# A change to a kernel

A Trainium2 kernel in raw Bass. Each change is traced through the code before it is run; then its result is given, and at the end why.

## The inputs

From the reference program:

~~~python
D_MODEL = 1024
BATCH = 1
SEQ = 2048
DEPTH = 1
HEAD_DIM = 64
N_HEADS_A = 8
N_KV_A = 2
N_HEADS_B = 8
D_A = N_HEADS_A * HEAD_DIM
D_KV_A = N_KV_A * HEAD_DIM
D_B = N_HEADS_B * HEAD_DIM
D_MIX = D_A + D_B
D_IN = D_A + 2 * D_KV_A + 3 * D_B
D_FF = 4 * D_MODEL
D_PLE = 256
GRID_W = 64
ROPE_THETA = 10000.0
ROPE_HALF = HEAD_DIM // 2
Q_BLOCK = 128
DILATED_PATTERNS = ((128, 1), (512, 4), (2048, 16))
N_BUCKETS = 32
MAX_DISTANCE = 1024
EPS = 1e-6
NEG_BIG = -1e30
kernel_name = "hymba_axial_gqa_dilated_swa_encoder_layer"
_drawn_inputs = setup_inputs
def setup_inputs(seed: int = 0) -> dict:
    key = jax.random.key(seed)
    ks = jax.random.split(key, 20)
    nrm = lambda k, shape, scale: jax.random.normal(k, shape, jnp.float32) * scale
    gain = lambda k, shape: 1.0 + 0.05 * jax.random.normal(k, shape, jnp.float32)
    return {
        "x": nrm(ks[0], (BATCH, SEQ, D_MODEL), 1.0),
        "p": nrm(ks[1], (DEPTH, BATCH, SEQ, D_PLE), 1.0),
        "w_in": nrm(ks[2], (DEPTH, D_MODEL, D_IN), D_MODEL ** -0.5),
        "g_attn_pre": gain(ks[3], (DEPTH, D_MODEL)),
        "g_q": gain(ks[4], (DEPTH, HEAD_DIM)),
        "g_k": gain(ks[5], (DEPTH, HEAD_DIM)),
        "g_out_a": gain(ks[6], (DEPTH, D_A)),
        "g_out_b": gain(ks[7], (DEPTH, D_B)),
        "w_out": nrm(ks[8], (DEPTH, D_MIX, D_MODEL), D_MIX ** -0.5),
        "g_attn_post": gain(ks[9], (DEPTH, D_MODEL)),
        "rel_bias": nrm(ks[10], (N_BUCKETS, N_HEADS_B), 0.5),
        "g_mlp_pre": gain(ks[11], (DEPTH, D_MODEL)),
        "w_ff1": nrm(ks[12], (DEPTH, D_MODEL, D_FF), D_MODEL ** -0.5),
        "w_ff2": nrm(ks[13], (DEPTH, D_FF, D_MODEL), D_FF ** -0.5),
        "g_mlp_post": gain(ks[14], (DEPTH, D_MODEL)),
        "g_ple": gain(ks[15], (DEPTH, D_MODEL)),
        "w_ple_gate": nrm(ks[16], (DEPTH, D_MODEL, D_MODEL), D_MODEL ** -0.5),
        "w_ple_proj": nrm(ks[17], (DEPTH, D_PLE, D_MODEL), D_PLE ** -0.5),
    }
def setup_inputs(seed=0):
    import zlib
    import numpy as np
    out = dict(_drawn_inputs(seed))
    spreads = {}
    factors = {'g_ple': 23.875}
    for name, (base, spread) in spreads.items():
        noise = np.random.default_rng([zlib.crc32(name.encode()), seed]).standard_normal(out[name].shape)
        drawn = base * np.exp(spread * noise) if base else spread * noise
        out[name] = __import__('jax').numpy.asarray(drawn.astype(out[name].dtype))
    for name, factor in factors.items():
        out[name] = (out[name] * factor).astype(out[name].dtype)
    return out
~~~

## The kernel

This version passes the check below. Parts that the changes do not touch are left out, as marked.

~~~python
import math
from contextlib import ExitStack
import numpy as np
import concourse.bass as bass
from concourse import mybir
from concourse.alu_op_type import AluOpType as ALU
F32 = mybir.dt.float32
F32R = mybir.dt.float32r
ACT = mybir.ActivationFunctionType
AXX = mybir.AxisListType.X
P = 128
D = 1024
S = 2048
HD = 64
NHA, NKV, NHB = 8, 2, 8
# ... lines 16 to 21 left out
RES = 4
SUB = S // RES
PAD = 16
EPS = 1e-6
NEG = -1e30
BANK = 512
# ... lines 28 to 32 left out
OWN_W = 7 * P
TABLE_W = OWN_W + 7 * (P + 2 * PAD)
# ... lines 35 to 37 left out
class Kit:
    def __init__(self, nc, ctx, phase):
        self.nc, self.ctx, self.phase = nc, ctx, phase
    def sb(self, name, shape, dt=F32, side=None):
        return self.ctx.enter_context(self.nc.sbuf_tensor(f"{self.phase}_{name}", shape, dt, side=side))
    def banks(self, n=8):
        return [self.ctx.enter_context(self.nc.psum_tensor(f"{self.phase}_bank{i}", [P, BANK], F32)) for i in range(n)]
    def sem(self, name):
        return self.ctx.enter_context(self.nc.semaphore(f"{self.phase}_{name}"))
    def sems(self, name, n):
        return [self.sem(f"{name}{i}") for i in range(n)]
class HeadInputs:
    NU = S // P
    VT = NU + RES * RES
    QK_DMAS, V_DMAS = 4, 1 + 2 * RES * (RES - 1)
# ... lines 53 to 57 left out
        self.v_in = k.sb("v_in", [P, self.VT, HD])
        self.t_near = k.sb("t_near", [P, TABLE_W - OWN_W])
        self.t_own = [k.sb(f"t_own{u}", [P, 7 * P]) for u in range(2)]
        self.qk_dma, self.v_dma, self.t_dma = k.sem("qk_dma"), k.sem("v_dma"), k.sem("t_dma")
# ... lines 62 to 66 left out
    def load_v(self, sp, h):
        v_in, vB = self.v_in, self.scr["vB"]
# ... lines 69 to 127 left out
def project_phase(nc, x, w_in, g_pre, g_q, g_k, rope, ident_d, rel_bias, onehot, scr, step, ident, first):
# ... lines 129 to 141 left out
    with ExitStack() as ctx:
# ... lines 143 to 170 left out
        bank = k.banks()
# ... lines 172 to 336 left out
        def _(act):
# ... lines 338 to 352 left out
            with act.Fori(0, NBLK // 2) as it:
                for u in range(2):
                    b = it * 2 + u
                    for i in range(NCH):
# ... lines 357 to 359 left out
                        if i in SQRT_AT:
# ... lines 361 to 363 left out
                            act.activation(hs[:, which, 3, :, 0:n], hs[:, which, 2, :, 0:n], ACT.Sqrt,
                                           scale=(1.0 / HD, 1.0)[which]).then_inc(head_rstd, 1)
                        if i == NCH - 1 or GROUP_OF[i + 1] != g:
                            for t in range(TT):
# ... lines 368 to 381 left out
                                else:
                                    m = g - 1
                                    act.wait_ge(st_out[t], b * 64 + 16 + 16 * m)
                                    act.activation(st[:, t, :], acc[t][:], ACT.Copy,
                                                   scale=HD ** -0.5 if g == 2 else 1.0).then_inc(evicted, 1)
# ... lines 387 to 392 left out
                        if i in BIAS_AT:
# ... lines 394 to 398 left out
                            act.sem_inc(step, 1)
# ... lines 400 to 402 left out
        def _(ve):
            def normed(nb, t):
                ve.wait_ge(ssq_done, nb * TT + t + 1)
                a, z = t % 2, t % 2 + 1
                ve.tensor_scalar(ms[:, a:z], ssq[:, a:z], 1.0 / D, EPS, ALU.mult, ALU.add).then_inc(var_step, 1)
                ve.wait_ge(var_step, nb * TT + t + 1)
                ve.reciprocal(rec[:, a:z], ms[:, a:z]).then_inc(rec_done, 1)
# ... lines 410 to 412 left out
                ve.scalar_tensor_tensor(out=xn[:, a, :], in0=x_t[:, t, :], scalar=rstd[:, a:z], in1=g_row[:],
                                        op0=ALU.mult, op1=ALU.mult).then_inc(xn_done, 1)
            def lo_part(nb, t, par):
                for half in range(2):
                    at = (slice(None), slice(4 * half, 4 * half + 4), slice(t * P, (t + 1) * P))
                    ve.wait_ge(hi_done, (nb * TT + t) * 2 + half + 1)
                    ve.tensor_tensor(xT[par][1][at], tp[half][:].rearrange("p (k n) -> p k n", k=4),
                                     xT[par][0][at].bitcast(F32), ALU.subtract).then_inc(lo_done, 1)
            def head_rstds(b, which):
                n = (NHA, NKV)[which]
                for t in range(TT):
                    ve.wait_ge(evicted, b * (NG * TT) + TT + TT * which + t + 1)
                    ve.tensor_reduce(hs[:, which, 0, t, 0:n], sq[:, t, 0:n * HD].rearrange("p (h d) -> p h d", h=n),
                                     AXX, ALU.add).then_inc(head_step, 1)
# ... lines 427 to 431 left out
                ve.reciprocal(hs[:, which, 2, :, 0:n], hs[:, which, 1, :, 0:n]).then_inc(head_rec, 1)
            def gained_tables(b, which):
# ... lines 434 to 441 left out
                ve.tensor_tensor(table_g[:, which, :, HD + half:2 * HD], rope_t[:, :, HD + half:2 * HD],
                                 g_h[:, 0:half].unsqueeze(1).broadcast_to([P, TT, half]), ALU.mult).then_inc(table_ready, 1)
            def rotated(b, which, t):
# ... lines 445 to 452 left out
                ve.tensor_tensor(y1, heads(src[:, t, :]), hs[:, which, 3, t, 0:n].unsqueeze(2).broadcast_to([P, n, HD]),
                                 ALU.mult).then_inc(rot_step, 1)
# ... lines 455 to 464 left out
                ve.tensor_tensor(o1[:, :, half:HD], y1[:, :, 0:half], sin[:, :, half:HD].broadcast_to([P, n, half]),
                                 ALU.mult).then_inc(rot_step, 1)
                ve.wait_ge(rot_step, done + 2)
                ve.tensor_tensor(y1, y1, cos, ALU.mult).then_inc(rot_step, 1)
                ve.wait_ge(rot_step, done + 3)
                ve.tensor_tensor(o1, o1, y1, ALU.add).then_inc(ko_ready if which else qo_ready, 1)
# ... lines 471 to 499 left out
def mixer_a_phase(nc, scr, step, ident, first, heads, w_ff2, w_late):
    NT = S // P
    G = NHA // NKV
    NC = 2 * G
    NR = 4
    with ExitStack() as ctx:
# ... lines 506 to 509 left out
        v_hl = k.sb("v_hl", [P, NT, NKV, 2 * HD], F32R)
# ... lines 511 to 513 left out
        oT = k.sb("oT", [P, 2, BANK])
# ... lines 515 to 520 left out
        scale = k.sb("scale", [P, 2, 2, G])
        den = k.sb("den", [P, 2, 2, G])
        dscaled = k.sb("dscaled", [P, 2, G])
        dsum = k.sb("dsum", [P, G])
        rden = k.sb("rden", [P, G])
# ... lines 526 to 528 left out
        out_acc = [ctx.enter_context(nc.psum_tensor(f"mixa_out_acc{i}", [P, BANK], F32)) for i in range(2)]
        turn_banks = [turned[0][:], turned[1][:]] + [score[:, i * BANK:(i + 1) * BANK] for i in range(2, 4)]
        NKB = NT // 4
        k_in, q_dma, v_dma = first.k_in, first.q_dma, k.sem("v_dma")
        wt_in, wt_done, wt_out = k.sem("wt_in"), k.sem("wt_done"), k.sem("wt_out")
        kt_done, kt_hi, kt_lo = k.sem("kt_done"), k.sem("kt_hi"), k.sem("kt_lo")
        v_hi, v_lo = k.sem("v_hi"), k.sem("v_lo")
# ... lines 536 to 539 left out
        o_done, fold_done, half_done, y_done = (k.sem(n) for n in ("o_done", "fold_done", "half_done", "y_done"))
        y_out = k.sems("y_out", 2)
        rows_out = k.sem("rows_out")
        set_done = k.sem("set_done")
# ... lines 544 to 553 left out
        def _(sp):
            sp.dma_start(v_raw[:], scr["vA"].rearrange("(j p) c -> p j c", p=P)).then_inc(v_dma, 16)
            sp.wait_ge(qt_done, 2)
            first.load_q(sp, slice(P, 2 * P))
            def store(g, row, count):
                sp.wait_ge(y_done, count)
# ... lines 560 to 611 left out
            sp.wait_ge(rows_out, 16 * NHB)
# ... lines 613 to 624 left out
        def _(pool):
            pool.memset(pT[0][:, 2:4, :].bitcast(F32), 0.0).then_inc(set_done, 1)
            pool.memset(pT[1][:, 2:4, :].bitcast(F32), 0.0).then_inc(set_done, 1)
            pool.memset(heads.v_in[:, heads.NU:, :], 0.0)
            pool.memset(factor[:], 0.0).then_inc(set_done, 1)
            pool.memset(y_half[:], 0.0).then_inc(set_done, 1)
# ... lines 631 to 637 left out
            pool.wait_ge(v_dma, 16)
            pool.tensor_scalar(v_hl[:, :, :, 0:HD], v_parts, 1.0, 0.0, ALU.mult, ALU.add).then_inc(v_hi, 1)
            pool.wait_ge(v_hi, 1)
            pool.tensor_tensor(v_hl[:, :, :, HD:2 * HD], v_parts, v_hl[:, :, :, 0:HD].bitcast(F32), ALU.subtract
                               ).then_inc(v_lo, 1)
            def merged(U, w):
                pool.wait_ge(exp_done, U * NC + NC)
                pool.wait_ge(row_done, U * 2 + 1)
                pool.tensor_tensor(below[:], nrow[:].unsqueeze(1).broadcast_to([P, 2, G]), nmax[:, w, :, :],
                                   ALU.subtract).then_inc(merge, 1)
                pool.wait_ge(scale_done, U + 1)
                pool.tensor_tensor(dscaled[:], den[:, w, :, :], scale[:, w, :, :], ALU.mult).then_inc(merge, 1)
                pool.wait_ge(merge, U * MERGE + 2)
                pool.tensor_tensor(dsum[:], dscaled[:, 0, :], dscaled[:, 1, :], ALU.add).then_inc(merge, 1)
                pool.wait_ge(row_done, U * 2 + 2)
                pool.tensor_tensor(factor[:, w, :, :], scale[:, w, :, :], rden[:].unsqueeze(1).broadcast_to([P, 2, G]),
                                   ALU.mult).then_inc(merge, 1)
            def summed(count, slot, stored, step_at):
                pool.wait_ge(half_done, count * 2)
                pool.tensor_tensor(y_half[:, 0, :], y_half[:, 0, :], y_half[:, 1, :], ALU.add).then_inc(merge, 1)
                parts = y_half[:, 0, :].rearrange("p (h a d) -> p h a d", h=G, a=2)
                pool.wait_ge(merge, step_at)
                pool.wait_ge(y_out[slot], stored)
                pool.tensor_tensor(y_st[:, slot, :].rearrange("p (h d) -> p h d", h=G), parts[:, :, 0, :],
                                   parts[:, :, 1, :], ALU.add).then_inc(y_done, 1)
            def query_split(V, g):
                pool.wait_ge(qt_raw, V + 1)
                pool.sem_inc(step, 1)
# ... lines 666 to 669 left out
                pool.tensor_tensor(lower, q_raw[HD:P, :], lower.bitcast(F32), ALU.subtract).then_inc(qt_lo, 1)
                pool.wait_ge(qt_lo, V * 2)
            def block_sums(n, w):
                b11, b12, b21, b22, both, other = block_of
                if w == 0:
                    pool.wait_ge(wt_in, n * 64 + 64)
                    pool.tensor_tensor(both, b11, b22, ALU.add).then_inc(wt_done, 1)
                    pool.tensor_tensor(other, b12, b22, ALU.subtract).then_inc(wt_done, 1)
                else:
                    pool.wait_ge(wt_done, n * 5 + 2)
                    pool.tensor_tensor(b12, b11, b12, ALU.add).then_inc(wt_done, 1)
                    pool.wait_ge(wt_done, n * 5 + 3)
                    pool.tensor_tensor(b11, b21, b11, ALU.subtract).then_inc(wt_done, 1)
                    pool.wait_ge(wt_done, n * 5 + 4)
                    pool.tensor_tensor(b21, b21, b22, ALU.add).then_inc(wt_done, 1)
            def unit(it, w):
                U = it * 2 + w
# ... lines 687 to 693 left out
            def split_late(m):
                pool.wait_ge(wt_in, m * 32 + (T_IN + 32))
                pool.wait_ge(wt_out, m * 32 + T_OUT)
                pool.sem_inc(step, 1)
                for i in range(2):
# ... lines 699 to 701 left out
                    pool.sem_inc(step, 1)
# ... lines 703 to 716 left out
        def _(pe):
# ... lines 718 to 737 left out
            def values(U, g, s):
                half = s // (NT // 2)
                pe.wait_ge(lo_done, U * NT + s + 3)
                if s == 0:
                    pe.wait_ge(half_done, U * 2 + 1)
                if s == NT // 2:
                    pe.wait_ge(qt_raw, U + 3)
                for part in range(2):
                    mm = pe.matmul(out_acc[half][:], v_hl[:, s, g, :], pT[part][:, s % NR, :],
                                   start=s % (NT // 2) == 0 and part == 0,
                                   stop=s % (NT // 2) == NT // 2 - 1 and part == 1)
                mm.then_inc(pv_done, 1)
            def fold_out(count, half):
                pe.wait_ge(o_done, count)
                for h in range(G):
                    mm = pe.transpose(out_acc[half][:, h * P:(h + 1) * P], oT[:, half, h * P:(h + 1) * P], ident[:])
                mm.then_inc(fold_done, 1)
# ... lines 755 to 757 left out
            def turn_keys(n):
# ... lines 759 to 763 left out
                for j in range(4):
                    mm = pe.transpose(turn_banks[n if n < NKB else n % 2][:, j * P:(j + 1) * P],
                                      k_raw[:, j0 + j, g * P:(g + 1) * P], ident[:])
# ... lines 767 to 782 left out
            pe.wait_ge(v_lo, 1)
            pe.wait_ge(set_done, 4)
            pe.wait_ge(qt_lo, 2)
            pe.matmul(out_acc[1][:], v_hl[:, NT - 3, 1, :], pT[0][:, 2, :], start=True, stop=False)
            with pe.Fori(0, NT) as it:
                for w in range(2):
                    U = it * 2 + w
                    for s in range(NT):
# ... lines 791 to 793 left out
                        for h in range(G):
                            mm = pe.transpose(turned[s % 2][:, h * P:(h + 1) * P], prob[w][:, h, s * P:(s + 1) * P],
                                              ident[:])
                        mm.then_inc(t_done, 1)
                        if s < 2:
                            values(U - 1, 1 - w, s + NT - 2)
                        else:
                            values(U, w, s - 2)
# ... lines 802 to 805 left out
                        if s == 6:
                            turn_queries(U + 2, w, out_acc[1])
                        if s == 12:
                            fold_out(U * 2 + 2, 0)
            values(2 * NT - 1, 1, NT - 2)
            values(2 * NT - 1, 1, NT - 1)
            fold_out(4 * NT + 1, 1)
        @block.scalar
        def _(act):
            def query_hi(V, g, bank):
                act.wait_ge(qt_done, V + 1)
                act.activation(qT[g][:].rearrange("p h n -> p (h n)"), bank[:], ACT.Copy).then_inc(qt_raw, 1)
            def query_out(V, bank):
                act.wait_ge(qt_done, V + 1)
                act.wait_ge(qt_lo, V * 2 - 2)
                act.activation(q_raw, bank[:], ACT.Copy).then_inc(qt_raw, 1)
            def exponential(V, par, c):
                half, h = c // G, c % G
                act.wait_ge(nm_done, V * NC + c + 1)
                act.activation(prob[par][:, h, half * 2 * BANK:(half + 1) * 2 * BANK],
                               score[:, 2 * (c % 2) * BANK:2 * (c % 2 + 1) * BANK], ACT.Exp,
                               bias=nmax[:, par, half, h:h + 1], accum_out=den[:, par, half, h:h + 1]
                               ).then_inc(exp_done, 1)
            def sums_out(U, half):
                act.wait_ge(pv_done, U * NT + (half + 1) * NT // 2 + 4)
                act.activation(oT[:, half, :], out_acc[half][:], ACT.Copy).then_inc(o_done, 1)
            query_hi(0, 0, out_acc[0])
            query_hi(1, 1, out_acc[1])
            def keys_hi(n):
                act.wait_ge(kt_done, n + 1)
                act.activation(kT[n // NKB][0][:, n % NKB * BANK:(n % NKB + 1) * BANK],
                               turn_banks[n if n < NKB else n % 2], ACT.Copy).then_inc(kt_hi, 1)
# ... lines 838 to 843 left out
            with act.Fori(0, NT) as it:
                for w in range(2):
                    U = it * 2 + w
                    for s in range(NT):
                        act.wait_ge(t_done, U * NT + s + 1)
                        act.wait_ge(pv_done, U * NT + s + 1)
                        act.activation(pT[0][:, s % NR, :], turned[s % 2][:], ACT.Copy).then_inc(hi_done, 1)
                        if s == 0:
                            exponential(U, w, NC - 1)
                        elif s % 2 == 0:
                            exponential(U + 1, 1 - w, s // 2 - 1)
                        if s == 3:
                            sums_out(U - 1, 1)
                            act.wait_ge(merge, U * MERGE + 1)
                            act.activation(scale[:, w, :, :], below[:], ACT.Exp).then_inc(scale_done, 1)
                        if s == 7:
                            query_out(U + 2, out_acc[1])
# ... lines 861 to 864 left out
        def _(ve):
            def query_lo(V, g, bank):
                ve.wait_ge(qt_raw, V + 1)
                lower = qT[g][HD:P, :, :].rearrange("p h n -> p (h n)")
                ve.tensor_tensor(lower, bank[HD:P, :], lower.bitcast(F32), ALU.subtract).then_inc(qt_lo, 1)
# ... lines 870 to 874 left out
            def output(count, slot, half):
                ve.wait_ge(fold_done, count)
                ve.tensor_tensor(y_half[:, half, :].rearrange("p (h d) -> p h d", h=G),
                                 out_acc[half][:].rearrange("p (h d) -> p h d", h=G),
                                 factor[:, slot, half, :].unsqueeze(2).broadcast_to([P, G, 2 * HD]), ALU.mult
                                 ).then_inc(half_done, 1)
            query_lo(0, 0, out_acc[0])
            query_lo(1, 1, out_acc[1])
            def keys_lo(n):
                at = slice(n % NKB * BANK, (n % NKB + 1) * BANK)
                ve.wait_ge(kt_hi, n + 1)
                ve.tensor_tensor(kT[n // NKB][1][:, at], turn_banks[n if n < NKB else n % 2],
                                 kT[n // NKB][0][:, at].bitcast(F32), ALU.subtract).then_inc(kt_lo, 1)
# ... lines 888 to 894 left out
            with ve.Fori(0, NT) as it:
                for w in range(2):
                    U = it * 2 + w
                    for s in range(NT):
                        ve.wait_ge(hi_done, U * NT + s + 1)
                        ve.tensor_tensor(pT[1][:, s % NR, :], turned[s % 2][:], pT[0][:, s % NR, :].bitcast(F32),
                                         ALU.subtract).then_inc(lo_done, 1)
# ... lines 902 to 906 left out
                        if s == 5:
                            output(U * 2 + 1, 1 - w, 1)
                            ve.wait_ge(merge, U * MERGE + 3)
                            ve.reciprocal(rden[:], dsum[:]).then_inc(row_done, 1)
                        if s == 13:
                            ve.wait_ge(merge, U * MERGE + 4)
                            ve.wait_ge(y_done, U + 1)
                            output(U * 2 + 2, w, 0)
            output(4 * NT + 1, 1, 1)
def mixer_b_phase(nc, scr, step, ident, heads, feed, consts):
    NU = 16
    NK = 8
    VT = heads.VT
    WIDE = P + 2 * PAD
    SW = S + 2 * PAD
    SLOTS = 4
    with ExitStack() as ctx:
        k = Kit(nc, ctx, "mixb")
        q_in, k_in, v_in, t_near, t_own = heads.q_in, heads.k_in, heads.v_in, heads.t_near, heads.t_own
        kT = [[k.sb(f"kT{u}{h}", [P, SW], F32R) for h in range(2)] for u in range(2)]
        qT = [k.sb(f"qT{u}", [P, S], F32R) for u in range(2)]
        v_hl = [k.sb(f"v_hl{u}", [P, VT, 2 * HD], F32R) for u in range(2)]
        t_oth = [k.sb(f"t_oth{u}", [P, 6, P]) for u in range(2)]
        t_end = [k.sb(f"t_end{u}", [P, 3, RES, P]) for u in range(2)]
        prob = k.sb("prob", [P, SLOTS, 2 * BANK])
        pT = k.sb("pT", [P, 2, NK, 2, P], F32R)
        pmax = k.sb("pmax", [P, SLOTS, 3])
        nmax = k.sb("nmax", [P, SLOTS])
# ... lines 935 to 941 stand in the diff
        out_acc = [ctx.enter_context(nc.psum_tensor(f"mixb_out_acc{i}", [P, BANK], F32)) for i in range(2)]
        set_done = k.sem("set_done")
        qk_dma, v_dma, t_dma = heads.qk_dma, heads.v_dma, heads.t_dma
        t_done_pool = k.sem("t_done_pool")
# ... lines 946 to 957 stand in the diff
        to_of = lambda m: slice(PAD * (m >= 4) + m % 4 * BANK, PAD * (m >= 4) + (m % 4 + 1) * BANK)
        first_tile = lambda n: int(n % RES in (0, RES - 1))
        first_own = lambda n: int(n % RES == RES - 1)
        @block.sync
        def _(sp):
# ... lines 963 to 969 stand in the diff
                sp.wait_ge(t_done_pool, h * T_COPIES + T_COPIES)
# ... lines 971 to 977 stand in the diff
            def one(h, par, nxt):
                store(h, 0)
                store(h, 1)
                load_next(h + 1, nxt)
                store(h, 2)
                store(h, 3)
                next_tables(h + 1, 1 - par, nxt)
            load_next(0, 1)
            next_tables(0, 0, 1)
            with sp.Fori(0, NHB // 2 - 1) as it:
                for u in range(2):
                    one(it * 2 + u, u, it * 2 + 2 + u)
            one(NHB - 2, 0, 0)
            feed.load_consts(sp, *consts)
            store(NHB - 1, 0)
            sp.wait_ge(y_out[0], 32 * NHB)
            sp.wait_ge(y_out[1], 32 * NHB - 16)
            for t in range(TT):
                feed.load_y(sp, scr, t)
            for c in range(1, 4):
                store(NHB - 1, c)
            for s in y_out:
                sp.wait_ge(s, 32 * NHB + 16)
# ... lines 1001 to 1003 left out
            sp.wait_ge(t_dma, 32 * (NHB + 1))
            sp.wait_ge(qk_dma, 16 * QK_DMAS * (NHB + 1))
            sp.wait_ge(v_dma, 16 * V_DMAS * (NHB + 1))
        @block.gpsimd
        def _(pool):
            for u in range(2):
                for h in range(2):
                    pool.memset(kT[u][h][:, 0:PAD].bitcast(F32), 0.0)
                    pool.memset(kT[u][h][:, PAD + S:SW].bitcast(F32), 0.0).then_inc(set_done, 1)
# ... lines 1013 to 1031 stand in the diff
                        v, to = 3 - r + x, x - (x > r)
                        a = near[:, v:v + z - x, 0:PAD]
                        both = bass.AP(a.tensor, a.offset, [[TABLE_W - OWN_W, P], [WIDE, z - x], [P + PAD, 2], [1, PAD]])
                        pool.tensor_copy(sided(1, r)[:, to:to + z - x, :, :], both).then_inc(t_done_pool, 1)
                        pool.tensor_copy(sided(0, r)[:, to:to + z - x, 1, :], near[:, v:v + z - x, PAD + P:WIDE]
                                         ).then_inc(t_done_pool, 1)
# ... lines 1038 to 1046 stand in the diff
                raw = raw_of(m)
# ... lines 1048 to 1094 stand in the diff
        @block.tensor
        def _(pe):
            def scores(N, par, n):
                r, b = n // RES, n % RES
                if not (isinstance(N, int) and N < 2):
                    pe.wait_ge(add_done, N * 3 - 3)
                sc = score[n % 2]
                q = qT[par][:, n * P:(n + 1) * P]
                for part in range(2):
                    kt = kT[par][part]
                    main = kt[:, PAD:PAD + S].rearrange("p (r m) -> p r m", r=RES)
                    own = first_own(n)
                    pe.matmul(sc[:, first_tile(n) * P:BANK], q, main[:, r, own * P:(own + RES - first_tile(n)) * P],
                              start=part == 0, stop=part == 1)
                at = BANK + PAD
                runs = [x for x in ((0, r), (r + 1, RES)) if x[1] > x[0]]
                for a, z in runs:
                    for part in range(2):
                        t = kT[par][part][:, a * SUB + b * P:a * SUB + b * P + WIDE]
                        wide = bass.AP(t.tensor, t.offset, [[SW, P], [SUB, z - a], [1, WIDE]])
                        mm = pe.matmul(sc[:, at:at + (z - a) * WIDE], q, wide, start=part == 0, stop=part == 1)
                    at += (z - a) * WIDE
                mm.then_inc(sc_done, 1)
            def turn(N, n):
                pe.wait_ge(exp_done, N + 1)
                for half in range(2):
                    if not (isinstance(N, int) and N == 0):
                        pe.wait_ge(lo_done, N * 2 + half - 1)
                    for j in range(0 if half else first_tile(n), 4):
                        c = 4 * half + j
                        mm = pe.transpose(turned[half][:, j * P:(j + 1) * P], prob[:, n % SLOTS, c * P:(c + 1) * P],
                                          ident[:])
                    mm.then_inc(t_done, 1)
            def values(N, h, par, n):
                r, b = n // RES, n % RES
                c0 = first_tile(n)
# ... lines 1131 to 1147 stand in the diff
            pe.wait_ge(set_done, 9)
            pe.wait_ge(pre_lo, 5)
# ... lines 1150 to 1156 stand in the diff
                    h = it * 2 + par
                    for n in range(NU):
                        N = h * NU + n
                        if n < NU - 2:
                            scores(N + 2, par, n + 2)
# ... lines 1162 to 1172 stand in the diff
            def first_hi(m):
# ... lines 1174 to 1180 stand in the diff
                act.activation(p, p, ACT.Exp, bias=nmax[:, n % SLOTS:n % SLOTS + 1],
                               accum_out=den[:, n % SLOTS:n % SLOTS + 1]).then_inc(exp_done, 1)
            def turned_hi(N, n):
                for half in range(2):
                    act.wait_ge(t_done, N * 2 + half + 1)
                    j = 0 if half else first_tile(n)
                    act.activation(pT[:, n % 2, 4 * half + j:4 * half + 4, 0, :],
                                   turned[half][:, j * P:].rearrange("p (c n) -> p c n", n=P), ACT.Copy
                                   ).then_inc(hi_done, 1)
# ... lines 1190 to 1195 stand in the diff
            exponential(0, 0)
            value_hi(0, 0)
            exponential(1, 1)
            turned_hi(0, 0)
            with act.Fori(0, NHB // 2) as it:
                for par in range(2):
                    h = it * 2 + par
                    for n in range(NU):
                        N = h * NU + n
# ... lines 1205 to 1210 stand in the diff
                m = FIRST_ORDER[n]
                ve.wait_ge(pre_hi, n + 1)
                if m < 4:
                    low = qT[0][HD:P, to_of(m)]
                    ve.tensor_tensor(low, raw_of(m)[HD:P, :], low.bitcast(F32), ALU.subtract).then_inc(pre_lo, 1)
                else:
# ... lines 1217 to 1225 stand in the diff
                sc, slot = score[n % 2], n % SLOTS
                c0, own = first_tile(n), first_own(n)
                wide = sc[:, BANK + PAD:2 * BANK - PAD].rearrange("p (x n) -> p x n", n=WIDE)
                e = sc[:, BANK:BANK + PAD]
                ends = bass.AP(e.tensor, e.offset, [[2 * BANK, P], [WIDE, RES], [1, 2 * PAD]])
                at_oth, at_end = BANK, BANK + 3 * P
                parts = ((prob[:, slot, c0 * P:BANK], sc[:, c0 * P:BANK],
                          t_own[par][:, (3 - b + own) * P:(7 - b + own - c0) * P]),
                         (prob[:, slot, at_oth:at_end].rearrange("p (x n) -> p x n", n=P), wide[:, :, PAD:PAD + P],
# ... lines 1235 to 1237 left out
                ve.wait_ge(sc_done, N + 1)
                ve.sem_inc(step, 1)
                for i, (to, of, table) in enumerate(parts):
                    ve.tensor_tensor_reduce(to, of, table, 1.0, -3.0e38, ALU.add, ALU.max,
                                            pmax[:, slot, i:i + 1]).then_inc(add_done, 1)
                ve.wait_ge(add_done, N * 3 + 3)
                ve.tensor_reduce(nmax[:, slot:slot + 1], pmax[:, slot, :], AXX, ALU.max, negate=True).then_inc(nm_done, 1)
            def turned_lo(N, n):
                for half in range(2):
                    j = 0 if half else first_tile(n)
                    at = pT[:, n % 2, 4 * half + j:4 * half + 4, :, :]
                    ve.wait_ge(hi_done, N * 2 + half + 1)
                    ve.tensor_tensor(at[:, :, 1, :], turned[half][:, j * P:].rearrange("p (c n) -> p c n", n=P),
                                     at[:, :, 0, :].bitcast(F32), ALU.subtract).then_inc(lo_done, 1)
# ... lines 1252 to 1262 stand in the diff
            ve.wait_ge(t_done_pool, T_COPIES)
            add_bias(0, 0, 0)
            add_bias(1, 0, 1)
            first_lo(6)
            first_lo(7)
            value_lo(0, 0)
            turned_lo(0, 0)
            with ve.Fori(0, NHB // 2) as it:
                for par in range(2):
                    h = it * 2 + par
                    for n in range(NU):
                        N = h * NU + n
                        if n < NU - 2:
                            add_bias(N + 2, par, n + 2)
                        else:
# ... lines 1278 to 1290 stand in the diff
    GROUPS = D_FF // (NF * P)
    NP = 7
    HALF = BT // 2
    FF = [c for g in range(GROUPS) for c in
          [("f", g, j) for j in range(NF)] + [("m", g, n, q) for n in range(NP) for q in range(2)]]
    BLOCK_OF = (("t", 1), ("t", 3), ("t", 0), ("w", 0), ("w", 3), ("t", 4), ("t", 2))
    C11, C12, C21, C22 = (0, 0), (0, 1), (1, 0), (1, 1)
    GOES_TO = (((C12, 1), (C22, 1)), ((C11, 1), (C21, 1)), ((C11, 1), (C22, 1)), ((C21, 1), (C22, -1)),
# ... lines 1299 to 1303 left out
    before = lambda i: max([k for k in same(i) if k < i], default=max(same(i)) - NA)
# ... lines 1305 to 1323 left out
    with ExitStack() as ctx:
# ... lines 1325 to 1340 left out
        bank = k.banks()
# ... lines 1342 to 1353 left out
        ple_done, ple_kept, prod_done, o_done = (k.sem(n) for n in ("ple_done", "ple_kept", "prod_done", "o_done"))
# ... lines 1355 to 1365 left out
        part = lambda m, half, z: rl[:, 2 * (m % 2) + half, z * HALF:(z + 1) * HALF]
# ... lines 1367 to 1384 left out
        def _(sp):
            def load_y(b, row, t):
# ... lines 1387 to 1390 left out
                sp.sem_inc(step, 1)
# ... lines 1392 to 1414 left out
            def store_out(b, t):
                sp.wait_ge(o_done, b * 8 + (4 + t) + 3)
# ... lines 1417 to 1427 left out
            def body(b, u, end=False):
                row = ((b + 1) % NBLK) * BT
                for i in range(NR4, NFF + NG3 if end else NCHB + NR4):
                    if i < NFF:
                        load_w(b * NFF + i, i, (u * NCHB + i) % NR4)
                    elif i < NCHB:
# ... lines 1434 to 1438 left out
                    if i == P_LOAD:
# ... lines 1440 to 1443 left out
                        sp.sem_inc(step, 1)
# ... lines 1445 to 1453 left out
                    if 1 <= t <= TT:
                        sp.wait_ge(xn_done, turn_at(b) + 4 + t)
                        sp.wait_ge(h2_out[t - 1], b * 16 + 16)
                        sp.sem_inc(step, 1)
# ... lines 1458 to 1469 left out
        def _(pool):
            pool.sem_inc(c_lo, NCOMB)
            pool.sem_inc(o_done, 2)
            pool.sem_inc(prod_done, 2)
            pool.sem_inc(p_lo, 1)
            def split(C, slot, nth):
                pool.wait_ge(w_dma[slot], nth * 16)
                pool.wait_ge(w_used, C - NSPL4 + 2)
                pool.sem_inc(step, 1)
                pool.tensor_scalar(w_sp[slot][:, 0, :], w_raw[:, slot, :], 1.0, 0.0, ALU.mult, ALU.add).then_inc(w_hi, 1)
            def low(slot):
                pool.tensor_tensor(w_sp[slot][:, 1, :], w_raw[:, slot, :], w_sp[slot][:, 0, :].bitcast(F32),
                                   ALU.subtract).then_inc(w_lo, 1)
# ... lines 1483 to 1662 left out
        def _(act):
# ... lines 1664 to 1666 left out
            def kept(q):
                act.wait_ge(ple_done, (NBLK - 1) * 8 + q + 1)
                act.activation(kept_at(q), fb[q % 2][:], ACT.Copy).then_inc(ple_kept, 1)
# ... lines 1670 to 1695 left out
            def turned_hi(i, t, gain, dst):
                for half in range(2):
                    act.wait_ge(tp_done, i * 2 + half + 1)
                    for j in range(4):
                        kk = 4 * half + j
                        ins = act.activation(dst[0][:, kk, t * P:(t + 1) * P], tp[half][:, j * P:(j + 1) * P], ACT.Copy,
                                             scale=gate_in[:, gain, kk:kk + 1])
                    ins.then_inc(hi_done, 1)
            def to_total(count, n, t, bank):
                act.wait_ge(acc_done, count)
                act.activation(total[:, t, n * BANK:(n + 1) * BANK], acc[bank][:], ACT.Copy).then_inc(ev_act, 1)
# ... lines 1707 to 1740 left out
            def body(b, u, end=False):
                def weight_hi(i):
# ... lines 1743 to 1745 left out
                    act.activation(w_sp[slot][:, 0, :], w_raw[:, slot, :], ACT.Copy).then_inc(w_hi_ff, 1)
                def mixed_hi(g, m):
                    act.wait_ge(s_step, step_at(b, g, m))
                    act.activation(mixed(0, m), sums[:], ACT.Copy).then_inc(c_hi, 1)
                def hidden_hi(g, j):
# ... lines 1751 to 1753 left out
                    if g == 0 and m < 2:
                        act.wait_ge(o_done, b * 8 + 2)
# ... lines 1756 to 1760 left out
                    act.activation(plain(0, half, m), part(m, half, half), ACT.Copy).then_inc(c_hi, 1)
                for i, c in enumerate(FF):
# ... lines 1763 to 1776 left out
                    if i == P_AT:
                        act.wait_ge(y_dma, b * 144 + (16 if end else 32 * TT + 16))
                        act.wait_ge(acc_done, acc_at(b) + (2 * NP * (GROUPS - 1) + 2))
                        act.activation(flat(0, 0, 1), y_in[:], ACT.Copy).then_inc(p_hi, 1)
# ... lines 1781 to 1814 left out
        def _(ve):
            def inverse(i, slot, parts, width):
# ... lines 1817 to 1820 left out
                ve.reciprocal(rec[:, slot, 0:parts], ms[:, slot, 0:parts]).then_inc(rec_done, 1)
# ... lines 1822 to 1983 left out
def bias_constants():
# ... lines 1985 to 1987 left out
    for v, diff in enumerate((-3, -2, -1, None, 1, 2, 3, 0)):
# ... lines 1989 to 1992 left out
        count = (dist <= 64) * 1 + ((dist <= 256) & (rel % 4 == 0)) + ((dist <= 1024) & (rel % 16 == 0))
# ... lines 1994 to 1999 left out
    both = np.concatenate([onehot, log_count[None]], 0)
    near = both[:, 0:7, BANK - PAD - P:BANK + PAD + P]
# ... lines 2002 to 2029 left out
def layer(nc, rel_bias, onehot, x, w_in, rope, ident_d, w_ff2, w_tail, g_out, g_mlp_pre, g_ple,
# ... lines 2031 to 2034 left out
    scr = {n: nc.dram_tensor(f"scr_{n}", shape, F32, kind="Internal").ap() for n, shape in shapes.items()}
    NF1 = D_FF * D // (P * FeedInputs.CW)
    assert NSPLIT == w_tail.shape[0] - NF1
    with nc.semaphore("step") as step, ExitStack() as ctx:
        whole = Kit(nc, ctx, "layer")
        ident = whole.sb("ident", [P, P])
# ... lines 2041 to 2065 left out
~~~

## The check

Each version is built for the chip and then run in the instruction-level simulator with its race detector on. The run must end, and the outputs must be finite and agree with the reference within bounds. A version can fail by a data race, a semaphore race, a deadlock, NaN or inf, wrong values, a read of memory that it has not written, or a refusal by the build. The simulator fills memory that was never written with NaN and refuses most reads of bytes that still belong to an earlier tile.

## Change 1, to the kernel above

~~~diff
--- before.py
+++ after.py
@@ -935,7 +935,8 @@
         den = k.sb("den", [P, SLOTS])
         rden = k.sb("rden", [P, SLOTS])
         oT = k.sb("oT", [P, 2, 2 * P])
-        y_part = k.sb("y_part", [P, 2, 2, 2 * P])
+        o_sum = k.sb("o_sum", [P, 2, P])
+        y_part = k.sb("y_part", [P, 2, 2, P])
         y_st = k.sb("y_st", [P, 2, 4, HD])
         score = [ctx.enter_context(nc.psum_tensor(f"mixb_score{i}", [P, 2 * BANK], F32)) for i in range(2)]
         turned = [ctx.enter_context(nc.psum_tensor(f"mixb_turned{i}", [P, BANK], F32)) for i in range(2)]
@@ -946,12 +947,13 @@
         pre_hi, pre_lo, v_hi, v_lo = (k.sem(n) for n in ("pre_hi", "pre_lo", "v_hi", "v_lo"))
         sc_done, add_done, nm_done, exp_done = (k.sem(n) for n in ("sc_done", "add_done", "nm_done", "exp_done"))
         t_done, hi_done, lo_done, pv_done = (k.sem(n) for n in ("t_done", "hi_done", "lo_done", "pv_done"))
-        o_done, fold_done, y_done = (k.sem(n) for n in ("o_done", "fold_done", "y_done"))
-        y_ready = k.sem("y_ready")
+        o_done, sum_done, fold_done, y_done = (k.sem(n) for n in ("o_done", "sum_done", "fold_done", "y_done"))
+        rden_done, y_ready = k.sem("rden_done"), k.sem("y_ready")
         y_out = k.sems("y_out", 2)
         QK_DMAS, V_DMAS = heads.QK_DMAS, heads.V_DMAS
         T_COPIES = 2 + 6 * (RES - 1)
         PRE = 8
+        V_PARTS = 4
         FIRST_ORDER = (4, 0, 5, 6, 7, 1, 2, 3)
         block = ctx.enter_context(nc.Block())
         raw_of = lambda m: (q_in if m < 4 else k_in)[:, m % 4 * BANK:(m % 4 + 1) * BANK]
@@ -963,7 +965,7 @@
             def load_next(h, nxt):
                 sp.wait_ge(pre_lo, h * PRE + PRE)
                 heads.load_qk(sp, nxt)
-                sp.wait_ge(v_lo, h + 1)
+                sp.wait_ge(v_lo, h * V_PARTS + V_PARTS)
                 heads.load_v(sp, nxt)
             def next_tables(h, par, nxt):
                 sp.wait_ge(add_done, h * (3 * NU) + 6)
@@ -971,7 +973,7 @@
                 heads.load_near(sp, nxt)
                 heads.load_own(sp, nxt, 1 - par)
             def store(h, c):
-                sp.wait_ge(y_ready, h * 16 + (4 * c + 7))
+                sp.wait_ge(y_ready, h * 8 + (2 * c + 4))
                 a = scr["yB"][4 * c * P:4 * (c + 1) * P, bass.ds(h * HD, HD)]
                 sp.dma_start(bass.AP(a.tensor, a.offset, [[D_AB, P], [P * D_AB, 4], [1, HD]]),
                              y_st[:, c % 2, :, :]).then_inc(y_out[c % 2], 16)
@@ -1013,19 +1015,22 @@
                 pool.memset(t_end[u][:], NEG).then_inc(set_done, 1)
             for s in y_out:
                 pool.sem_inc(s, 16)
-            pool.memset(oT[:, 1, :], 0.0).then_inc(set_done, 1)
+            pool.memset(o_sum[:, 1, :], 0.0).then_inc(set_done, 1)
             pool.memset(rden[:, SLOTS - 1:SLOTS], 0.0).then_inc(set_done, 1)
             pool.memset(y_part[:, 1, :, :], 0.0).then_inc(set_done, 1)
-            pool.sem_inc(o_done, 1)
-            pool.sem_inc(y_done, 1)
+            pool.sem_inc(sum_done, 1)
+            pool.sem_inc(rden_done, 1)
+            pool.sem_inc(y_done, 2)
             pool.sem_inc(y_ready, 1)
-            def tables(par):
+            def other_tables(par):
                 near = t_near[:].rearrange("p (v n) -> p v n", v=7)
                 for i, v in enumerate((0, 4)):
                     pool.tensor_copy(t_oth[par][:, 3 * i:3 * i + 3, :], near[:, v:v + 3, PAD:PAD + P]
                                      ).then_inc(t_done_pool, 1)
+            def end_tables(par, residues):
+                near = t_near[:].rearrange("p (v n) -> p v n", v=7)
                 sided = lambda e, r: t_end[par][:, e, r, PAD:P - PAD].rearrange("p (x s n) -> p x s n", s=2, n=PAD)
-                for r in range(RES):
+                for r in residues:
                     for x, z in ((0, r), (r + 1, RES)):
                         if x == z:
                             continue
@@ -1038,9 +1043,10 @@
                         pool.tensor_copy(sided(2, r)[:, to:to + z - x, 0, :], a).then_inc(t_done_pool, 1)
             pool.wait_ge(set_done, 9)
             pool.wait_ge(t_dma, 32)
-            tables(0)
+            other_tables(0)
+            end_tables(0, range(RES))
             def split_pre(h, par, m):
-                if m == 0:
+                if m == 4:
                     pool.wait_ge(qk_dma, h * (16 * QK_DMAS) + 16 * QK_DMAS)
                     pool.wait_ge(sc_done, (h - 1) * NU + 2)
                 pool.sem_inc(step, 1)
@@ -1048,47 +1054,58 @@
                 at = to_of(m)
                 hi = (qT[par] if m < 4 else kT[par][0])[:, at]
                 pool.tensor_scalar(hi, raw, 1.0, 0.0, ALU.mult, ALU.add).then_inc(pre_hi, 1)
-                pool.wait_ge(pre_hi, h * PRE + m + 1)
+                pool.wait_ge(pre_hi, h * PRE + (m - 4) % PRE + 1)
                 if m < 4:
                     low = qT[par][HD:P, at]
                     pool.tensor_tensor(low, raw[HD:P, :], low.bitcast(F32), ALU.subtract).then_inc(pre_lo, 1)
-                    pool.wait_ge(pre_lo, h * PRE + m + 1)
+                    pool.wait_ge(pre_lo, h * PRE + (m - 4) % PRE + 1)
                 else:
                     pool.tensor_tensor(kT[par][1][:, at], raw, hi.bitcast(F32), ALU.subtract).then_inc(pre_lo, 1)
-            def split_values(h, par):
-                pool.wait_ge(v_dma, h * (16 * V_DMAS) + 16 * V_DMAS)
+            def split_values(h, par, m):
+                if m == 0:
+                    pool.wait_ge(v_dma, h * (16 * V_DMAS) + 16 * V_DMAS)
                 pool.sem_inc(step, 1)
-                pool.tensor_scalar(v_hl[par][:, :, 0:HD], v_in[:], 1.0, 0.0, ALU.mult, ALU.add).then_inc(v_hi, 1)
-                pool.wait_ge(v_hi, h + 1)
-                pool.tensor_tensor(v_hl[par][:, :, HD:2 * HD], v_in[:], v_hl[par][:, :, 0:HD].bitcast(F32), ALU.subtract
-                                   ).then_inc(v_lo, 1)
+                at = slice(m * (VT // V_PARTS), (m + 1) * (VT // V_PARTS))
+                hi, low = v_hl[par][:, at, 0:HD], v_hl[par][:, at, HD:2 * HD]
+                pool.tensor_scalar(hi, v_in[:, at, :], 1.0, 0.0, ALU.mult, ALU.add).then_inc(v_hi, 1)
+                pool.wait_ge(v_hi, h * V_PARTS + m + 1)
+                pool.tensor_tensor(low, v_in[:, at, :], hi.bitcast(F32), ALU.subtract).then_inc(v_lo, 1)
+            def halves(N, n):
+                pool.wait_ge(o_done, N + 1)
+                pool.sem_inc(step, 1)
+                pool.tensor_tensor(o_sum[:, n % 2, :], oT[:, n % 2, 0:P], oT[:, n % 2, P:2 * P], ALU.add
+                                   ).then_inc(sum_done, 1)
             def summed(h, e):
-                pool.wait_ge(y_done, h * NU + (2 * e + 4))
-                pool.sem_inc(step, 1)
-                both = y_part[:, e % 2, :, :]
-                pool.tensor_tensor(both[:, :, 0:P], both[:, :, 0:P], both[:, :, P:2 * P], ALU.add).then_inc(y_ready, 1)
-                pool.wait_ge(y_ready, h * 16 + (2 * e + 4))
+                pool.wait_ge(y_done, h * NU + (2 * e + 5))
                 if e % 2 == 0:
                     pool.wait_ge(y_out[e // 2 % 2], h * 32 + (e // 4 * 16 + 16))
                 pool.sem_inc(step, 1)
+                both = y_part[:, e % 2, :, :]
                 pool.tensor_tensor(y_st[:, e // 2 % 2, e % 2 * 2:e % 2 * 2 + 2, :], both[:, :, 0:HD], both[:, :, HD:P],
                                    ALU.add).then_inc(y_ready, 1)
             with pool.Fori(0, NHB // 2) as it:
                 for par in range(2):
                     h = it * 2 + par
-                    summed(h - 1, 7)
-                    for m in range(PRE):
-                        split_pre(h + 1, 1 - par, m)
-                        if m % 2 == 1:
-                            summed(h, m // 2)
-                    split_values(h + 1, 1 - par)
-                    summed(h, 4)
-                    pool.wait_ge(t_dma, h * 32 + 64)
-                    pool.wait_ge(add_done, h * (3 * NU) + 6)
-                    pool.sem_inc(step, 1)
-                    tables(1 - par)
-                    summed(h, 5)
-                    summed(h, 6)
+                    for n in range(NU):
+                        halves(h * NU + n, n)
+                        if n < PRE:
+                            split_pre(h + 1, 1 - par, (n + 4) % PRE)
+                        elif n == PRE:
+                            pool.wait_ge(t_dma, h * 32 + 64)
+                            pool.wait_ge(add_done, h * (3 * NU) + 6)
+                            pool.sem_inc(step, 1)
+                            other_tables(1 - par)
+                            end_tables(1 - par, (0,))
+                        elif n == PRE + 1:
+                            end_tables(1 - par, (1, 2))
+                        elif n == PRE + 2:
+                            end_tables(1 - par, (3,))
+                        elif n < PRE + 3 + V_PARTS:
+                            split_values(h + 1, 1 - par, n - (PRE + 3))
+                        if n == 0:
+                            summed(h - 1, 7)
+                        elif n % 2 == 0:
+                            summed(h, n // 2 - 1)
             summed(NHB - 1, 7)
         def others(r):
             return [x for x in range(RES) if x != r]
@@ -1131,17 +1148,16 @@
                 tiles = ([RES * r + first_own(n) + j for j in range(RES - c0)] + [RES * x + b for x in others(r)] +
                          [NU + RES * r + b])
                 pe.wait_ge(lo_done, N * 2 + 2)
-                pe.wait_ge(y_done, N + 1)
+                pe.wait_ge(y_done, N + 2)
+                if n == 0:
+                    pe.wait_ge(v_lo, h * V_PARTS + V_PARTS)
                 for c, vt in enumerate(tiles, c0):
                     mm = pe.matmul(out_acc[n % 2][:, 0:2 * P], v_hl[par][:, vt, :],
                                    pT[:, n % 2, c, :, :].rearrange("p h n -> p (h n)"), start=c == c0, stop=c == NK - 1)
                 mm.then_inc(pv_done, 1)
             def fold_out(count, n):
-                pe.wait_ge(o_done, count)
-                for part in range(2):
-                    mm = pe.transpose(out_acc[n % 2][:, part * P:(part + 1) * P], oT[:, n % 2, part * P:(part + 1) * P],
-                                      ident[:])
-                mm.then_inc(fold_done, 1)
+                pe.wait_ge(sum_done, count)
+                pe.transpose(out_acc[n % 2][:, 0:P], o_sum[:, n % 2, :], ident[:]).then_inc(fold_done, 1)
             for sc in score:
                 for at in (BANK, 2 * BANK - P):
                     pe.transpose(sc[:, at:at + P], ident[:], ident[:])
@@ -1150,7 +1166,6 @@
             scores(0, 0, 0)
             scores(1, 0, 1)
             pe.wait_ge(pre_lo, PRE)
-            pe.wait_ge(v_lo, 1)
             turn(0, 0)
             with pe.Fori(0, NHB // 2) as it:
                 for par in range(2):
@@ -1162,11 +1177,10 @@
                         else:
                             if n == NU - 2:
                                 pe.wait_ge(pre_lo, h * PRE + 2 * PRE)
-                                pe.wait_ge(v_lo, h + 2)
                             scores(N + 2, 1 - par, n + 2 - NU)
                         turn(N + 1, (n + 1) % NU)
+                        values(N, h, par, n)
                         fold_out(N + 1, n - 1)
-                        values(N, h, par, n)
             fold_out(NHB * NU + 1, NU - 1)
         @block.scalar
         def _(act):
@@ -1174,7 +1188,7 @@
                 act.activation((qT[0] if m < 4 else kT[0][0])[:, to_of(m)], raw_of(m), ACT.Copy).then_inc(pre_hi, 1)
             def value_hi(h, par):
                 act.wait_ge(v_dma, h * (16 * V_DMAS) + 16 * V_DMAS)
-                act.activation(v_hl[par][:, :, 0:HD], v_in[:], ACT.Copy).then_inc(v_hi, 1)
+                act.activation(v_hl[par][:, :, 0:HD], v_in[:], ACT.Copy).then_inc(v_hi, V_PARTS)
             def exponential(N, n):
                 act.wait_ge(nm_done, N + 1)
                 p = prob[:, n % SLOTS, first_tile(n) * P:]
@@ -1190,6 +1204,10 @@
             def sums_out(N, n):
                 act.wait_ge(pv_done, N + 1)
                 act.activation(oT[:, n % 2, :], out_acc[n % 2][:, 0:2 * P], ACT.Copy).then_inc(o_done, 1)
+            def output(count, n):
+                act.wait_ge(fold_done, count)
+                act.activation(y_part[:, n // 2 % 2, n % 2, :], out_acc[n % 2][:, 0:P], ACT.Copy,
+                               scale=rden[:, n % SLOTS:n % SLOTS + 1]).then_inc(y_done, 1)
             act.wait_ge(qk_dma, 16 * QK_DMAS)
             for m in FIRST_ORDER:
                 first_hi(m)
@@ -1205,6 +1223,11 @@
                         turned_hi(N + 1, n + 1)
                         exponential(N + 2, n + 2)
                         sums_out(N, n)
+                        if n % 2 == 1:
+                            act.wait_ge(y_ready, h * 8 + (n // 2 + 1))
+                            act.wait_ge(rden_done, h * 8 + (n // 2 + 2))
+                        output(N + 1, (n - 1) % NU)
+            output(NHB * NU + 1, NU - 1)
         @block.vector
         def _(ve):
             def first_lo(n):
@@ -1217,9 +1240,9 @@
                     ve.tensor_tensor(kT[0][1][:, to_of(m)], raw_of(m), kT[0][0][:, to_of(m)].bitcast(F32), ALU.subtract
                                      ).then_inc(pre_lo, 1)
             def value_lo(h, par):
-                ve.wait_ge(v_hi, h + 1)
+                ve.wait_ge(v_hi, h * V_PARTS + V_PARTS)
                 ve.tensor_tensor(v_hl[par][:, :, HD:2 * HD], v_in[:], v_hl[par][:, :, 0:HD].bitcast(F32), ALU.subtract
-                                 ).then_inc(v_lo, 1)
+                                 ).then_inc(v_lo, V_PARTS)
             def add_bias(N, par, n):
                 r, b = n // RES, n % RES
                 edge = 0 if b == 0 else 2 if b == RES - 1 else 1
@@ -1252,11 +1275,7 @@
             def sums_of_two(N, n):
                 at = slice(n % SLOTS - 1, n % SLOTS + 1)
                 ve.wait_ge(exp_done, N + 1)
-                ve.reciprocal(rden[:, at], den[:, at])
-            def output(count, n):
-                ve.wait_ge(fold_done, count)
-                ve.tensor_scalar(y_part[:, n // 2 % 2, n % 2, :], out_acc[n % 2][:, 0:2 * P],
-                                 rden[:, n % SLOTS:n % SLOTS + 1], None, ALU.mult).then_inc(y_done, 1)
+                ve.reciprocal(rden[:, at], den[:, at]).then_inc(rden_done, 1)
             for n in range(6):
                 first_lo(n)
             ve.wait_ge(t_dma, 32)
@@ -1278,13 +1297,9 @@
                             if n == NU - 2:
                                 ve.wait_ge(t_done_pool, h * T_COPIES + 2 * T_COPIES)
                             add_bias(N + 2, 1 - par, n + 2 - NU)
-                        if n % 2 == 1:
-                            ve.wait_ge(y_ready, h * 16 + (n // 2 * 2 + 1))
-                        output(N + 1, (n - 1) % NU)
                         if n % 2 == 0:
                             sums_of_two(N + 1, n + 1)
                         turned_lo(N + 1, n + 1)
-            output(NHB * NU + 1, NU - 1)
 def feed_phase(nc, x, w_ff2, w_tail, pT_d, scr, out, step, ident, feed):
     CW, NR4 = feed.CW, feed.NR4
     NF = 8
~~~

### Trace

1. Hunks in order.
- Buffers: `o_sum` [P,2,P] is added and `y_part` shrinks to [P,2,2,P]. Per partition that is +1024 B and −2048 B.
- Semaphores: `sum_done` and `rden_done` are added, with `V_PARTS = 4`.
- Sync: `load_next` waits `v_lo` at h*4+4; `store` waits `y_ready` at h*8+2c+4.
- Pool setup: memset of `o_sum[:,1]`; presets sum_done 1, rden_done 1, y_done 2, y_ready 1. `tables` is split in two.
- Pool: `split_pre` runs in order 4..7,0..3; `split_values` runs in four parts; `halves` is new; `summed` has one add; the loop is per unit.
- PE: `values` waits y_done N+2 and, at n==0, `v_lo`; `fold_out` is one transpose of `o_sum`, now after `values`.
- Act: `value_hi` increments by 4; `output` moves here from Vector.
- Vector: `value_lo` waits and increments by 4; the reciprocal increments `rden_done`; `output` and its waits go.

2. Is the setup count still right? `pe.wait_ge(set_done, 9)`: four from kT, two from t_end, then o_sum, rden and y_part make 9. The dummy first fold `fold_out(1, -1)` reads `o_sum[:,1]`, which is memset. `oT[:,1]` loses its memset, but its first reader is `halves(1)`, after `sums_out(1)` has written all of it.

3. Is the arithmetic the same? out_acc holds (hi|lo of V) on partitions and (hi|lo of p) in 256 columns. `halves` adds the column halves, the transpose gives [query, 128], `scale=rden` scales per query partition, and `summed` adds 0:HD and HD:P. Scaling after the sum is linear. The result is the earlier product in another rounding order. Act reading PSUM with Copy and a [P,1] scale is a form already used in `turned_hi(i, t, gain, dst)`. Pool's new operands, oT, o_sum and y_part, are all in SBUF.

4. y_done. The output in iteration K brings it to 2+K+1. `values(N)` reuses the bank of unit N−2, whose output is in iteration N−1: value N+2, exactly the wait. N=0: 2, the preset. N=1: 3, after the dummy output. N=127: 129.
Could Act meet the wait for 2 in place of the preset? Act's first output needs `fold_done` 1, and PE issues that fold after `values(0)` has passed the wait, so only the preset can.
`summed(h,e)` needs unit 2e+1, output in iteration 16h+2e+2: 16h+2e+5, as written. `summed(-1,7)` waits 3, the dummy. The last waits 131; the total is 2+129=131.

5. sum_done and the folds. `fold_out(N+1)` needs the preset plus halves 0..N−1, which is N+1. The last fold waits 129 = 1+128. Does `halves(N)` overwrite `o_sum[n%2]` early? It waits o_done N+1, from `sums_out(N)`, from `values(N)`, which PE issues after the fold of unit N−2. The Trainium skill states that matmuls start and complete in program order, so the read is over.
Does `sums_out(N)` overwrite oT early? `values(N)` follows a fold that waited for sum_done N, which includes `halves(N-2)`. Ordered.

6. PSUM banks. In iteration N, values uses out_acc[n%2], and the fold and output use the other. The fold waits, through halves, for `sums_out(N-1)` to have read that bank. The next `values` on it waits for the output. No two engines meet in a bank. The fold's start flag clears bits in a bank whose group has stopped.

7. rden now crosses engines. Sums at even n writes slots n%4 and n%4+1. At n=1 Act waits 8h+2: preset 1 plus 8h plus the sum at n=0. At n=15 it waits 8h+9: all eight sums of the head, which covers unit 15's output at the next n=0. Each even n uses the preceding odd wait.
Can Vector overwrite a slot while Act reads it? Slot n%4+1 was unit N−3, output in iteration N−2, y_done N+1. In iteration N Vector first does `add_bias(N+2)`, waiting sc_done N+3; PE issued that score after `values(N-1)` had waited y_done N+1. So the read has completed.
The preset precedes the tables in Pool's stream, and Vector waits `t_done_pool` before its first sum, so Vector's increments do not stand in for it.

8. y_part and y_ready. `summed(h,e)` leaves 8h+e+3. Act at n=1 waits 8h+1 = `summed(h-1,6)`, the last reader of half 0; n=3: 8h+2 = `summed(h-1,7)`; n=15: 8h+8 = `summed(h,5)`. `store(h,c)` waits 8h+2c+4 = `summed(h,2c+1)`. The last, 66, equals 56+7+3. For y_st, e=4 of head 0 waits y_out[0] at 32: the 16 preset plus `store(0,0)`.

9. Splits. First part for head 1: m=4 gives pre_hi 8+0+1=9, above the 8 from Act; m=3 gives 16. Overwriting kT and qT is guarded at m==4 by sc_done 16h+2, past the last score of head h−1. VT=32 splits into 4×8. Act and Vector give v_hi and v_lo 4 each; Pool's first part waits v_hi 5. `values` at n==0 waits 4h+4 on every head, replacing the two removed waits. Overwriting v_hl[1-par] in iteration 11 follows o_done 16h+12, beyond all of head h−1's values.
Is an increment of 4 on a compute instruction allowed? The Trainium skill's summary gives 1 for compute semaphores. The passing kernel has `pool.sem_inc(c_lo, NCOMB)` and `pool.sem_inc(s, 16)`, but that is a different call; no printed `then_inc` on compute exceeds 1. This stays a small open risk.

10. Tables: 2 plus six runs times 3 gives 20 = T_COPIES. Head h makes the next head's in iterations 8 to 10, after add_done 48h+6. Vector asks for them at n=14.

11. Can it lock? PE iteration N needs halves(N−1), Pool iteration N−1; before it, Pool's `summed` needs Act's output of iteration N−2 at most, whose fold needs halves(N−3). Act at odd n needs a summed from Pool iteration n−3.
Sync: `load_next(h+1)` now blocks until Pool iteration 14. Pool until then needs y_out from `store(h,0)` (n=10), both issued earlier than `load_next`; at n=14 Pool runs `split_values` part 3 before `summed(h,6)`, which needs `store(h,1)`, also earlier. t_dma at n=8 comes from `next_tables(h)` in the previous turn, after `store(h-1,3)`, whose y_ready comes from Pool n=0. At head 7 it waits 288 = 32*9, the loads made. No cycle.

12. Weighing. No printed line yields a fault. The riskiest new access is Vector rewriting `rden` while Act reads it, closed by `pe.wait_ge(y_done, N + 2)` through sc_done to `add_bias`. The residue is `then_inc(v_hi, V_PARTS)`. The forecast is a pass.

Verdict before the run: it passes the check (chance of passing: 86 in 100).

### Result

The version passed the check. It also gave the right result on a Trainium2 chip.

## Why change 1 passed

A near version failed with a data race:

~~~text
PsumBankConflict: PSUM bank conflict (core 0): PE WRITE(mixb_out_acc1) and the earlier Activation READ(mixb_out_acc1) both use PSUM bank 7, partitions 0-31, and nothing orders them: the earlier instruction is Activation instruction #1228 and engine PE is only synchronized with Activation instructions through #1226.
Prior Instruction I-7929 : ACT Activation wait:S[mixb_fold_done]>=R[Activation_tmp_7910] out=[dt.float32@mixb_y_part_set+384:[[512, 128], [1, 128]]] in=[dt.float32@mixb_out_acc1_set+256:[[512, 128], [1, 128]], 0, dt.float32@mixb_rden_set+3:[[4, 128], [1, 1]], 0] func=ActivationFunctionType.Copy  update:S[mixb_y_done]++1
[cut]
~~~

From that version to this one:

~~~diff
--- before.py
+++ after.py
@@ -955,5 +955,4 @@
         PRE = 8
         V_PARTS = 4
-        FOLD_AT = slice(2 * P, 3 * P)
         FIRST_ORDER = (4, 0, 5, 6, 7, 1, 2, 3)
         block = ctx.enter_context(nc.Block())
@@ -1150,4 +1149,5 @@
                          [NU + RES * r + b])
                 pe.wait_ge(lo_done, N * 2 + 2)
+                pe.wait_ge(y_done, N + 2)
                 if n == 0:
                     pe.wait_ge(v_lo, h * V_PARTS + V_PARTS)
@@ -1158,6 +1158,5 @@
             def fold_out(count, n):
                 pe.wait_ge(sum_done, count)
-                pe.wait_ge(y_done, count)
-                pe.transpose(out_acc[n % 2][:, FOLD_AT], o_sum[:, n % 2, :], ident[:]).then_inc(fold_done, 1)
+                pe.transpose(out_acc[n % 2][:, 0:P], o_sum[:, n % 2, :], ident[:]).then_inc(fold_done, 1)
             for sc in score:
                 for at in (BANK, 2 * BANK - P):
@@ -1208,5 +1207,5 @@
             def output(count, n):
                 act.wait_ge(fold_done, count)
-                act.activation(y_part[:, n // 2 % 2, n % 2, :], out_acc[n % 2][:, FOLD_AT], ACT.Copy,
+                act.activation(y_part[:, n // 2 % 2, n % 2, :], out_acc[n % 2][:, 0:P], ACT.Copy,
                                scale=rden[:, n % SLOTS:n % SLOTS + 1]).then_inc(y_done, 1)
             act.wait_ge(qk_dma, 16 * QK_DMAS)
~~~

The tightest place is the pair of `out_acc` banks. `values(N)` writes bank `n % 2`, whose last reader is Activation's `output` of unit N−2, run in iteration N−1. That increment brings `y_done` to N+2, exactly what `pe.wait_ge(y_done, N + 2)` asks before the matmuls.

The near version lacked that line in `values` and had `pe.wait_ge(y_done, count)` in `fold_out` instead. The last fold before `values(N)` has count N. With the preset 2, this covers outputs only through iteration N−3, so the read for unit N−2 is left unordered.

The message names that read: an ACT Activation on `mixb_out_acc1_set+256` into `mixb_y_part_set+384`, with `rden` slot 3, so a unit with n % 4 = 3. PE is known only through #1226, and the read is #1228. The PE writer is not printed, but only `values` and `fold_out` write `out_acc`, and the old wait did cover the fold's own bank, so it is a matmul of `values`.

`FOLD_AT` put the fold beside the matmul's columns `0:2 * P`. Disjoint columns do not help. The deciding rule, in the message and in the Trainium skill's PSUM page, is that ordering is owed per bank and 32-partition quadrant.

The trace in hindsight. The forecast was right. Step 4 decided it: `y_done` N+2 recounts as the preset 2 plus N outputs, through iteration N−1. Step 6 applies it to the banks.

Step 7's "Each even n uses the preceding odd wait" is false at N=0, where no odd wait precedes. The dummy output there reads `rden` slot 3 from the memset, ordered by `set_done` 9 on PE and then `fold_done`. No harm follows.

Step 12 calls the `rden` overwrite the riskiest access, yet closes it with the same `y_done` line. The near run shows the bank conflict met first; a race on `rden` there is not run.

The doubt in steps 9 and 12 about `then_inc(v_hi, V_PARTS)` is settled: the build, the simulator and the chip all accepted it.

To carry over. When a PSUM evacuation moves to another engine or a wait moves between two writers of one bank, count for each writer which last read of that bank its wait covers, by bank and not by columns.
